# A change to a kernel

A Trainium2 kernel in Tile. Each change is traced through the code before it is run; then its result is given, and at the end why.

## The inputs

From the reference program:

~~~python
D_MODEL = 2048
BATCH = 1
SEQ = 256
DEPTH = 2
N_A_LAYERS = DEPTH // 2
N_B_LAYERS = DEPTH - N_A_LAYERS
RWKV_HEAD_DIM = 64
RWKV_HEADS = D_MODEL // RWKV_HEAD_DIM
DECAY_LORA = max(32, int(round(1.8 * D_MODEL ** 0.5 / 32)) * 32)
AAA_LORA = max(32, int(round(1.8 * D_MODEL ** 0.5 / 32)) * 32)
GATE_LORA = max(32, int(round(0.6 * D_MODEL ** 0.8 / 32)) * 32)
N_MIX = 6
GN_EPS = 64e-5
L2_EPS = 1e-12
HEAD_DIM = 64
N_Q_HEADS = D_MODEL // HEAD_DIM
N_KV_HEADS = max(1, N_Q_HEADS // 8)
Q_PER_KV = N_Q_HEADS // N_KV_HEADS
WINDOW = 128
BLOCK = 128
ROPE_THETA = 10000.0
D_FF = 4 * D_MODEL
RMS_EPS = 1e-6
kernel_name = "yoco_rwkv7_swa_sink_hybrid"
_drawn_inputs = setup_inputs
def setup_inputs(seed: int = 0) -> dict:
    key = jax.random.key(seed)
    ks = list(jax.random.split(key, 40))
    f32 = jnp.float32
    nxt = lambda: ks.pop()
    nrm = lambda shape, scale: jax.random.normal(nxt(), shape, f32) * scale
    D, nA, nB = D_MODEL, N_A_LAYERS, N_B_LAYERS
    H, N = RWKV_HEADS, RWKV_HEAD_DIM
    return {
        "x": nrm((BATCH, SEQ, D), 1.0),
        "a_norm": 1.0 + nrm((nA, D), 0.02),
        "a_mix": jax.random.uniform(nxt(), (nA, N_MIX, D), f32),
        "a_w_rkv": nrm((nA, 3, D, D), D ** -0.5),
        "a_w0": jax.random.uniform(nxt(), (nA, D), f32, -6.0, 0.0),
        "a_w1": nrm((nA, D, DECAY_LORA), D ** -0.5),
        "a_w2": nrm((nA, DECAY_LORA, D), 0.1 * DECAY_LORA ** -0.5),
        "a_a0": nrm((nA, D), 0.5),
        "a_a1": nrm((nA, D, AAA_LORA), D ** -0.5),
        "a_a2": nrm((nA, AAA_LORA, D), 0.1 * AAA_LORA ** -0.5),
        "a_g1": nrm((nA, D, GATE_LORA), D ** -0.5),
        "a_g2": nrm((nA, GATE_LORA, D), GATE_LORA ** -0.5),
        "a_k_k": 0.85 + nrm((nA, D), 0.05),
        "a_k_a": 1.0 + nrm((nA, D), 0.05),
        "a_r_k": nrm((nA, H, N), 0.1),
        "a_ln_x_w": 1.0 + nrm((nA, D), 0.02),
        "a_ln_x_b": nrm((nA, D), 0.02),
        "a_w_out": nrm((nA, D, D), D ** -0.5),
        "mlp_norm": 1.0 + nrm((DEPTH, D), 0.02),
        "mlp_w_up": nrm((DEPTH, D, D_FF), D ** -0.5),
        "mlp_w_down": nrm((DEPTH, D_FF, D), D_FF ** -0.5),
        "kv_norm": 1.0 + nrm((D,), 0.02),
        "w_kv": nrm((D, 2 * N_KV_HEADS * HEAD_DIM), D ** -0.5),
        "k_norm": 1.0 + nrm((HEAD_DIM,), 0.02),
        "b_norm": 1.0 + nrm((nB, D), 0.02),
        "b_w_q": nrm((nB, D, N_Q_HEADS * HEAD_DIM), D ** -0.5),
        "b_q_norm": 1.0 + nrm((nB, HEAD_DIM), 0.02),
        "b_sinks": nrm((nB, N_Q_HEADS), 0.5),
        "b_w_o": nrm((nB, N_Q_HEADS * HEAD_DIM, D), (N_Q_HEADS * HEAD_DIM) ** -0.5),
    }
def setup_inputs(seed=0):
    import zlib
    import numpy as np
    out = dict(_drawn_inputs(seed))
    spreads = {}
    factors = {'a_norm': 2.826,
     'a_w1': 8.0,
     'a_w2': 8.0,
     'a_k_k': 2.78,
     'a_ln_x_w': 5.281,
     'a_ln_x_b': 5.145,
     'kv_norm': 8.0,
     'k_norm': 8.0,
     'b_norm': 8.0,
     'b_q_norm': 8.0,
     'b_sinks': 64.0}
    for name, (base, spread) in spreads.items():
        noise = np.random.default_rng([zlib.crc32(name.encode()), seed]).standard_normal(out[name].shape)
        drawn = base * np.exp(spread * noise) if base else spread * noise
        out[name] = __import__('jax').numpy.asarray(drawn.astype(out[name].dtype))
    for name, factor in factors.items():
        out[name] = (out[name] * factor).astype(out[name].dtype)
    return out
~~~

## The kernel

This version passes the check below. Parts that the changes do not touch are left out, as marked.

~~~python
import math
from collections import deque
from itertools import chain
from contextlib import ExitStack
import numpy as np
import concourse.bass as bass
import concourse.tile as tile
from concourse import mybir
F32 = mybir.dt.float32
F32R = mybir.dt.float32r
AF = mybir.ActivationFunctionType
ALU = mybir.AluOpType
AX = mybir.AxisListType
P = 128
T = 256
D = 2048
KT = D // P
NPAIR = 16
NCH = 4
FF = 8192
RMS_EPS = 1e-6
GN_EPS = 64e-5
EM = math.exp(-0.5)
NXA, NXB = 32, 16
F0 = 0.6
F1 = (3.5, 1.5, 2.5, 2.0, 2.0)
FM = 1.2
FS = 1.3
SIDE = 1.2
PH, PR = 6, (5, 8)
PB = dict(acc=2, ps=2, mg=2, y=1, gn=1)
WB = dict(rv=3, bt=2, st=2, sv=2, ta=2, sq=2, ei=2, nr=2, mk=2)
VECS = ["a_norm", "mix0", "mix1", "mix2", "mix3", "mix4", "mix5", "w0", "a0", "k_k", "k_a", "r_k",
        "ln_w", "ln_b", "mlp_norm0", "kv_norm", "b_norm", "mlp_norm1"]
VI = {n: i for i, n in enumerate(VECS)}
def _consts():
    c = {}
    p = np.arange(P)
    c["ident"] = np.eye(P)
    c["hsel"] = p[:, None] // 64 == np.arange(2)[None, :]
    c["bones"] = (p[:, None] // 64 == p[None, :] // 64).astype(np.float32)
    s = p[:, None] % 64
    t = np.arange(64)[None, :]
    c["msc"] = np.concatenate([s <= t, s < t], axis=1)
    c["strict"] = s < t
    c["i64"] = s == t
    for b in (16, 32):
        c[f"off{b}"] = (s // (2 * b) == t // (2 * b)) & (s // b < t // b)
    sm = np.ones((P, NCH, 65))
    sm[:, :, 0] = 0
    c["scan"] = sm.reshape(P, -1)
    return _pack(c)
def _consts2():
    c = {}
    i = np.arange(P)[:, None]
    j = np.arange(P)[None, :]
    neg = -1e30
    own = np.where(j <= i, 0.0, neg)
    prev = np.where(j > i, 0.0, neg)
    c["amask"] = np.concatenate([own, prev, own], axis=1)
    half = 32
    inv = np.power(np.float32(10000.0), -np.arange(half, dtype=np.float32) / np.float32(half)).astype(np.float32)
    ang = np.arange(T, dtype=np.float32)[:, None] * inv[None, :]
    for nm, f in (("cos", np.cos), ("sin", np.sin)):
        v = f(ang.astype(np.float64)).astype(np.float32).reshape(2, P, half).transpose(1, 0, 2)
        c[nm] = v.reshape(P, 64)
    return _pack(c)
def _pack(c):
    at, parts, off = {}, [], 0
    for k, v in c.items():
        v = np.asarray(v, np.float32)
        at[k] = (off, v.shape[1])
        off += v.shape[1]
        parts.append(v)
    return np.ascontiguousarray(np.concatenate(parts, axis=1)), at
CST, CAT = _consts()
CST2, CAT2 = _consts2()
S1W = 7 * T + 4
def s1_views(x):
    def c3(a, w=64):
        return x[:, a:a + NCH * w].rearrange("p (c t) -> p c t", c=NCH)
    bk = x[:, 2 * T:4 * T].rearrange("p (c a t) -> p c a t", c=NCH, a=2)
    return c3(0), c3(T), bk, x[:, 4 * T:5 * T], c3(5 * T, 65), c3(6 * T + 4)
class K:
    def __init__(self, tc, d, out, stop=None, dbg=None):
        self.tc, self.nc, self.d, self.out, self.stop, self.dbg = tc, tc.nc, d, out, stop, dbg or {}
    def c(self, name):
        o, w = CAT[name]
        return self.cst[:, o:o + w]
    def c2(self, name):
        o, w = CAT2[name]
        return self.cst2[:, o:o + w]
    def vec(self, name, kt):
        i = VI[name] * KT + kt
        return self.par[:, i:i + 1]
    def xlt(self, name, dt=F32R, tag="xa"):
        shape = [P, 2, T] if dt == F32R else [P, 512]
        return self.xl.tile(shape, dt, tag=tag, bufs=NXA if tag == "xa" else NXB, name=name)
    def t2(self, tag, name):
        return self.wk.tile([P, 512], F32, tag=tag, bufs=WB[tag], name=name)
    def ps(self, name, tag="ps"):
        return self.pp.tile([P, 512], F32, tag=tag, bufs=PB[tag], name=name)
    def acc(self, name):
        self.nacc += 1
        return self.ps(name, self.acc_tags[self.nacc % len(self.acc_tags)])
    def split(self, raw, q, name):
        nc = self.nc
        src = raw[q // 2][:, (q % 2) * 512:(q % 2 + 1) * 512]
        wh = self.wsp.tile([P, 512], F32R, tag="wh", name=f"wh_{name}")
        wl = self.wsp.tile([P, 512], F32R, tag="wl", name=f"wl_{name}")
        nc.scalar.activation(wh, src, AF.Copy)
        nc.vector.tensor_tensor(wl, src, wh.bitcast(F32), ALU.subtract)
        return wh, wl
    def load(self, src, name):
        raws = []
        for a in range(0, src.shape[1], 1024):
            b = min(a + 1024, src.shape[1])
            raw = self.wraw.tile([P, 1024], F32, tag="raw", name=f"raw_{name}_{a}")
            self.nc.sync.dma_start(raw[:, :b - a], src[:, a:b])
            raws.append(raw)
        return raws
    def gemm_c(self, src, xt, name):
        nc = self.nc
        raw = self.load(src.rearrange("p k c -> p (k c)"), name)
        ps = self.acc(f"ps_{name}")
        for q in range(4):
            wh, wl = self.split(raw, q, f"{name}_{q}")
# ... lines 128 to 134 left out
    def gemm_t(self, srcs, xt, name, evac):
        nc = self.nc
        pss = [self.acc(f"ps_{name}_{t}") for t in range(2)]
        nk = 4 * len(srcs)
        for g, src in enumerate(srcs):
            raw = self.load(src.rearrange("p k c -> p (k c)"), f"{name}_{g}")
            for q in range(4):
                kb = 4 * g + q
                wh, wl = self.split(raw, q, f"{name}_{g}_{q}")
                for t in range(2):
                    tt = slice(t * P, (t + 1) * P)
                    nc.tensor.matmul(pss[t], xt[kb][:, 0, tt], wh, start=(kb == 0), stop=False)
                    nc.tensor.matmul(pss[t], xt[kb][:, 1, tt], wh, start=False, stop=False)
                    nc.tensor.matmul(pss[t], xt[kb][:, 0, tt], wl, start=False, stop=(kb == nk - 1))
        for t in range(2):
            evac(t, pss[t])
    def rsqrt(self, v, n, name):
        y = self.sm.tile([P, n], F32, tag=f"ry{n}", bufs=2, name=f"y_{name}")
        self.nc.gpsimd.tensor_tensor(y, v, self.mhalf[:, :n], ALU.pow)
        return y
    def rstd(self, h, name, vector=False):
        nc = self.nc
        ss = self.sm.tile([P, 2, 4], F32, tag="ss", name=f"ss_{name}")
        for t in range(2):
            for n in range(4):
                on_v = vector and n % 2 == 0
                junk = self.sm.tile([P, 512], mybir.dt.bfloat16, tag="junkv" if on_v else "junk", name=f"junk_{name}{t}{n}")
# ... lines 162 to 166 left out
        v = self.sm.tile([P, 2], F32, tag="ssv", name=f"v_{name}")
# ... lines 168 to 170 left out
    def rstd_row(self, rs, name):
        nc = self.nc
        ps = self.ps(f"rb_{name}")
        for t in range(2):
            dg = self.sm.tile([P, P], F32, tag="dg", name=f"dg_{name}{t}")
            nc.vector.tensor_scalar(dg, self.c("ident"), rs[:, t:t + 1], None, ALU.mult)
            nc.tensor.matmul(ps[:, t * P:(t + 1) * P], self.ones, dg, start=True, stop=True)
        rb = self.sm.tile([P, T], F32, tag="rb", name=f"rbs_{name}")
        nc.scalar.activation(rb, ps[:, :T], AF.Copy)
        return rb
    def xT(self, h, gains, name, tags, banks=("ps",)):
        nc = self.nc
        res = [[] for _ in gains]
        for g in range(KT // 2):
            ps = self.ps(f"xT_{name}{g}", banks[g % len(banks)])
            for jj in range(2):
                kt = 2 * g + jj
# ... lines 188 to 190 left out
            for jj in range(2):
                kt = 2 * g + jj
                src = ps[:, jj * T:(jj + 1) * T]
                for i, gn in enumerate(gains):
                    x = self.xlt(f"x_{name}{i}_{kt}", F32R, tags[i][kt // 8])
                    nc.scalar.activation(x[:, 0, :], src, AF.Copy, scale=self.vec(gn, kt))
                    nc.vector.scalar_tensor_tensor(x[:, 1, :], src, self.vec(gn, kt), x[:, 0, :].bitcast(F32),
                                                   ALU.mult, ALU.subtract)
                    res[i].append(x)
        return res
    def run(self):
        tc, nc, d = self.tc, self.nc, self.d
        with ExitStack() as es:
            self.cp = es.enter_context(tc.tile_pool(name="cp", bufs=1))
            self.xl = es.enter_context(tc.tile_pool(name="xl", bufs=1))
            self.wraw = es.enter_context(tc.tile_pool(name="wraw", bufs=4))
            self.wsp = es.enter_context(tc.tile_pool(name="wsp", bufs=3))
            self.cst = self.cp.tile([P, CST.shape[1]], F32, name="cst")
            self.par = self.cp.tile([P, len(VECS) * KT], F32, name="par")
            self.rowv = self.cp.tile([P, 160], F32, name="rowv")
            self.ones = self.cp.tile([P, P], F32, name="ones")
# ... lines 212 to 216 left out
            self.mhalf = self.cp.tile([P, 8], F32, name="mhalf")
            h = None
            nc.vector.memset(self.mhalf, -0.5)
            self.pp = es.enter_context(tc.tile_pool(name="pp", bufs=1, space=bass.MemoryType.PSUM))
            self.nacc = 0
            for stop, accs, part in (("rwkv", ("acc",), self.rwkv_in_order),
                                     ("mlp0", ("acc", "mg"), lambda h: self.mlp(h, 0, "xa", "xb")),
                                     ("attn", ("acc",), self.attention),
                                     (None, ("acc", "mg"), lambda h: self.mlp(h, 1, "xb", "xa"))):
                self.acc_tags = accs
                with tc.tile_pool(name=f"sm{stop}", bufs=1) as self.sm:
                    h = part(h)
# ... lines 229 to 231 left out
    def store(self, h):
        for t in range(2):
            for n in range(4):
                self.nc.sync.dma_start(self.out[t * P:(t + 1) * P, n * 512:(n + 1) * 512], h[t][n])
    def load_h(self, name, eng):
        h = [[None] * 4 for _ in range(2)]
        for n in range(4):
            for t in range(2):
                h[t][n] = self.xlt(f"{name}{t}{n}", F32)
                eng[t].dma_start(h[t][n], self.d["x"][t * P:(t + 1) * P, n * 512:(n + 1) * 512])
        return h
    def rwkv_in_order(self, h):
        with self.tc.manual_schedule(engines={mybir.EngineType.PE}):
            return self.rwkv()
    def fill(self, us):
        self.due = max(self.due, -2.0) + us
        while self.due > 0 and self.queue:
            c = next(self.queue[0], None)
            if c is None:
                self.queue.popleft()
            else:
                self.due -= c
                self.sdue += c
            while self.sdue > SIDE and self.side:
                self.side.popleft()()
                self.sdue -= SIDE
        if not self.queue:
            self.due = 0.0
    def drain(self, gen):
        for _ in gen:
            pass
    def product(self, src, xt, name, done, bank="acc"):
        nc = self.nc
        src = src.rearrange("p k c -> p (k c)")
        ps = self.ps(f"ps_{name}", bank)
        for q in range(4):
            if q % 2 == 0:
                raw = self.load(src[:, 512 * q:512 * q + 1024], f"{name}_{q}")
            wh, wl = self.split(raw, q % 2, f"{name}_{q}")
            for j in range(4):
# ... lines 272 to 276 left out
                if kt == KT - 1:
                    done(ps)
                yield 0.32
    def rwkv(self):
        tc, nc, d = self.tc, self.nc, self.d
        with ExitStack() as es:
            wk = es.enter_context(tc.tile_pool(name="wk", bufs=1))
            dr = es.enter_context(tc.tile_pool(name="dr", bufs=1, space=bass.MemoryType.DRAM))
            self.wk = wk
            self.queue, self.due, self.ob = deque(), 0.0, {}
            self.side, self.sdue = deque(), 0.0
            self.sp = [dr.tile([2, P, S1W - T], F32, name=f"sp{c}") for c in range(NPAIR // 2)]
            self.za = [dr.tile([64, 32, 64], F32, name=f"za{i}") for i in range(2)]
            self.zx = [dr.tile([4, 32, 32, 64], F32, name=f"zx{i}") for i in range(2)]
            hv = self.cp.tile([P, 4 * KT], F32, name="hv")
            def pv(name):
                i = VI[name] * KT
                return self.par[:, i:i + KT]
            nc.vector.tensor_scalar(hv[:, 0:16], pv("w0"), 0.5, None, ALU.mult)
            nc.vector.tensor_scalar(hv[:, 16:32], pv("a0"), 0.5, None, ALU.mult)
            nc.vector.tensor_scalar(hv[:, 32:48], pv("k_a"), 0.5, None, ALU.mult)
# ... lines 298 to 301 left out
            xn = [None] * KT
            banks = ("acc", "acc", "mg", "mg", "ps", "ps", "y", "gn")
            xps = []
            for g in range(KT // 2):
# ... lines 306 to 312 left out
                for jj in range(2):
                    kt = 2 * g + jj
                    for t in range(2):
                        nc.tensor.transpose(ps[:, jj * T + t * P:jj * T + (t + 1) * P],
                                            x[t][kt // 4][:, (kt % 4) * P:(kt % 4 + 1) * P], self.c("ident"))
                xps.append(ps)
            def lerp(i, kt, dst):
                nc.vector.scalar_tensor_tensor(dst, xn[kt][:, T:], self.vec(f"mix{i}", kt), xn[kt][:, :T],
                                               ALU.mult, ALU.add)
            def lerp_pool(i, kt, dst):
                nc.scalar.activation(dst, xn[kt][:, T:], AF.Copy, scale=self.vec(f"mix{i}", kt))
                nc.gpsimd.tensor_tensor(dst, dst, xn[kt][:, :T], ALU.add)
            def lerp_hl(i, nm, kt, f):
                lf = wk.tile([P, T], F32, tag="lf", bufs=2, name=f"lf{nm}{kt}")
                f(i, kt, lf)
                o = self.xlt(f"l{nm}{kt}")
                nc.scalar.activation(o[:, 0, :], lf, AF.Copy)
                nc.vector.tensor_tensor(o[:, 1, :], lf, o[:, 0, :].bitcast(F32), ALU.subtract)
                return o
            def key_done(s):
                ks = self.t2("rv", f"k_{s}").rearrange("p (j t) -> p j t", j=2)
                return ks, [lambda ps, j=j: self.join(ks[:, j], ps, f"k{2 * s + j}") for j in range(2)]
# ... lines 335 to 337 left out
            for s in range(2):
                kss[s], done = key_done(s)
                for j in range(2):
                    first.append(self.product(d["wrkv"][1, 2 * s + j], xk, f"k{2 * s + j}", done[j], ("acc", "mg")[s]))
            for q in range(4):
                for kt in range(4 * q, 4 * q + 4):
# ... lines 344 to 350 left out
                for gen in first:
                    for j in range(4):
                        next(gen)
            for gen in first:
                self.drain(gen)
            def lora1(i, wname, m, nm, bank, lf_, tags, lfs=None):
                per = 1024 // m // 4 * 4
                groups = [(a, min(a + P, m)) for a in range(0, m, P)]
                ps = self.ps(f"ps_{nm}", bank)
                pss = [ps[:, T * j:T * j + T] for j in range(len(groups))]
                lfs = {} if lfs is None else lfs
                for kt in range(KT):
                    if kt % per == 0:
                        raw = self.load(d[wname][:, kt:kt + per, :].rearrange("p k c -> p (k c)"), f"{nm}{kt}")[0]
                    for k in range(kt, min(kt + 4, KT)):
                        if k not in lfs:
                            lfs[k] = self.t2(tags[k % len(tags)], f"lf{nm}{k}")[:, :T]
                            lf_(i, k, lfs[k])
                    lf = lfs[kt]
                    o = (kt % per) * m
                    for (a, b), ps in zip(groups, pss):
                        nc.tensor.matmul(ps[:b - a], raw[:, o + a:o + b], lf, start=(kt == 0 and a == 0),
                                         stop=(kt == KT - 1), skip_group_check=True)
                    if kt == KT - 1:
                        lora_out[nm] = pss
                    yield 0.43 * len(groups)
            lora_out = {}
            hw = wk.tile([96, T], F32, name="hw")
            ha = wk.tile([96, T], F32, name="ha")
            self.hw, self.ha = hw, ha
            lw_, la_ = (lora1(3, "w1", 96, "w1", "ps", lerp_pool, ("st", "bt")),
                        lora1(4, "a1", 96, "a1", "ps", lerp, ("sv", "mk")))
            for _ in zip(lw_, la_):
                pass
            self.drain(la_)
            nc.scalar.activation(hw, lora_out["w1"][0][:96], AF.Tanh)
            nc.scalar.activation(ha, lora_out["a1"][0][:96], AF.Copy)
            lfg, gt = {}, {}
            def lerp_g(kt):
                if kt % 2 == 0:
                    gt[kt // 2] = self.xlt(f"lg{kt // 2}", F32)
                lfg[kt] = gt[kt // 2][:, kt % 2 * T:kt % 2 * T + T]
                lerp_pool(5, kt, lfg[kt])
            def g_lora():
                yield from lora1(5, "g1", 256, "g1", "acc", None, (), lfg)
                sg = wk.tile([P, 2, T], F32, name="sg")
                for j, gp in enumerate(lora_out["g1"]):
                    nc.scalar.activation(sg[:, j, :], gp, AF.Tanh, scale=0.5)
                nc.vector.tensor_scalar(sg, sg, 0.5, 0.5, ALU.mult, ALU.add)
                self.sg = sg
            def take(gen, n):
                for _ in range(n):
                    c = next(gen, None)
                    if c is None:
                        return
                    yield c
            gl = g_lora()
            zero = self.t2("ei", "zero")
            tc.keep_in_program_order(nc.gpsimd.memset(zero, 0.0))
            for z in self.zx:
                for q in range(4):
                    nc.sync.dma_start(z.rearrange("b r q t -> (b r q t)").rearrange("(a p t) -> a p t", a=4, p=P)[q], zero)
            xr, xv = [None] * KT, [None] * KT
            rvs = {}
            def rv_product(p, i):
                if p not in rvs:
                    rvs[p] = self.t2("rv", f"rv{p}")
                dst = rvs[p][:, :T] if i == 0 else rvs[p][:, T:]
                nm = ("r", "v")[i // 2]
                yield from self.product(d["wrkv"][i, p], (xr, xv)[i // 2], f"{nm}{p}",
                                        lambda ps: self.join(dst, ps, f"{nm}{p}"))
            side = self.key_low(0)
            ats = {}
            merge = chain.from_iterable(self.merges(c, ats) for c in range(8))
            for s in range(8):
                if s < 6:
                    kss[s + 2], done = key_done(s + 2)
                    for j in range(2):
                        self.queue.append(self.product(d["wrkv"][1, 2 * s + 4 + j], xk, f"k{2 * s + 4 + j}", done[j]))
                else:
                    self.queue.append(rv_product(s - 6, 0))
                    self.queue.append(take(gl, (8, 9)[s - 6]))
                if s == 0:
                    for kt in range(KT):
                        self.side.append(lambda kt=kt: xr.__setitem__(kt, lerp_hl(0, "r", kt, lerp)))
                if s == 6:
                    for kt in range(KT):
                        self.side.append(lambda kt=kt: lerp_g(kt))
                    for kt in range(4):
                        self.side.popleft()()
                    for kt in range(KT):
                        self.side.append(lambda kt=kt: xv.__setitem__(kt, lerp_hl(2, "v", kt, lerp_pool)))
                ks = kss.pop(s)
                side2 = self.key_norm(2 * s, ks, side)
                self.fill(F1[0])
                side3 = self.key_mid(2 * s, ks, side2)
                self.fill(F1[1])
                if s > 3:
                    next(merge)
                self.fill(F1[2])
                self.key_high(2 * s, side3, ats)
                if s > 3:
                    next(merge)
                if s < 7:
                    side = self.key_low(2 * s + 2)
                self.fill(F1[3])
                if s > 2:
                    next(merge)
                self.fill(F1[4])
                if s > 2:
                    next(merge)
                self.fill(100.0)
                if s % 2:
                    with tc.high_priority():
                        self.substitute(s // 2)
            stream = deque([(0, 2), (1, 2)] + [(p, i) for p in range(2, NPAIR) for i in (0, 2)])
            zs = []
            h = [[None] * 4 for _ in range(2)]
            ready = set()
            def products():
                while stream:
                    p, i = stream.popleft()
                    yield from rv_product(p, i)
                    if i == 2:
                        ready.add(p)
            def need(p):
                while p not in ready:
                    next(gp, None)
            gp = products()
            self.queue.append(gp)
            def merge_steps(n):
                for _ in range(n):
                    next(merge)
                    self.fill(FM)
            while self.side:
                self.side.popleft()()
            merge_steps(6)
            need(0)
            st = {0: self.prep_load(0)}
            for _ in self.prep(0, rvs[0], st[0]):
                self.fill(1.0)
            wo = {}
            def wo0():
                yield from self.wout_part(0, zs, wo)
            for p in range(NPAIR):
                if p in (1, 2):
                    merge_steps(4)
                if p == 13:
                    self.queue.append(wo0())
                extra = deque([(2, self.bonus(p, rvs[p], st[p]))])
                if p > 0:
                    extra.append((PH, self.post_pe(p - 1, post, zs)))
                if p + 1 < NPAIR:
                    st[p + 1] = self.prep_load(p + 1)
                    need(p + 1)
                    pr = self.prep(p + 1, rvs[p + 1], st[p + 1])
                    extra = deque(sorted([*extra, *((k, pr) for k in PR)], key=lambda e: e[0]))
                left = len(stream) * 5.1 + 18.0
                hop = [0]
                target = (left / (NPAIR - p) + 4.0) / 11
                def hopf():
                    hop[0] += 1
                    t = target
                    while extra and extra[0][0] <= hop[0]:
                        g = extra.popleft()[1]
                        t -= next(g, 0.0)
                    if t > 0:
                        self.fill(t)
                yps = self.chain(p, st.pop(p), hopf)
                while extra:
                    next(extra.popleft()[1], None)
                post = self.post(p, yps, self.ob[p])
            self.acc_tags = ("mg",)
            w1 = self.wout_part(1, zs, wo)
            for _ in range(8):
                next(w1)
            self.drain(self.post_pe(NPAIR - 1, post, zs))
            self.fill(100.0)
            self.drain(w1)
            def evac_n(n):
                def evac(t, ps):
                    xr = self.t2("rv", f"xr{t}{n}")
                    nc.scalar.dma_start(xr, d["x"][t * P:(t + 1) * P, n * 512:(n + 1) * 512])
                    h[t][n] = self.xlt(f"h{t}{n}", F32, "xa")
                    nc.vector.tensor_tensor(h[t][n], xr, ps, ALU.add)
                return evac
            for n in range(2):
                for t in range(2):
                    evac_n(n)(t, wo[n][t])
            self.acc_tags = ("acc", "mg")
            for n in range(2, 4):
                self.gemm_t([d["wout"][g, n] for g in range(4)], zs, f"wo{n}", evac_n(n))
            return h
    def wout_part(self, n, zs, out):
        nc, d = self.nc, self.d
        pss = [self.acc(f"ps_wo{n}_{t}") for t in range(2)]
        out[n] = pss
        for g in range(4):
            raw = self.load(d["wout"][g, n].rearrange("p k c -> p (k c)"), f"wo{n}_{g}")
            for q in range(4):
                kb = 4 * g + q
                wh, wl = self.split(raw, q, f"wo{n}_{g}_{q}")
                while len(zs) <= kb:
                    yield 100.0
                for t in range(2):
                    tt = slice(t * P, (t + 1) * P)
                    nc.tensor.matmul(pss[t], zs[kb][:, 0, tt], wh, start=(kb == 0), stop=False)
                    nc.tensor.matmul(pss[t], zs[kb][:, 1, tt], wh, start=False, stop=False)
                    nc.tensor.matmul(pss[t], zs[kb][:, 0, tt], wl, start=False, stop=(kb == KT - 1))
                    yield 0.64
    def join(self, dst, ps, name):
        nc = self.nc
        lo = self.wk.tile([P, T], F32, tag="lo", bufs=2, name=f"lo_{name}")
        nc.scalar.activation(lo, ps[:, T:], AF.Copy)
        nc.vector.tensor_tensor(dst, ps[:, :T], lo, ALU.add)
    def pair2(self, tag, name):
        return self.t2(tag, name).rearrange("p (j t) -> p j t", j=2)
    def key_low(self, p):
        nc, d, wk = self.nc, self.d, self.wk
        J = range(2)
        pd = wk.tile([P, 2, NCH, 65], F32, tag="pd", bufs=1, name=f"pd{p}")
        nc.gpsimd.memset(pd[:, :, :, 0:1], 0.0)
        ta = self.pair2("ta", f"ta{p}")
        for j in J:
            q = p + j
            lw = wk.tile([P, 2 * P], F32, tag="lw", bufs=2, name=f"lw2_{q}")[:96]
            nc.scalar.dma_start(lw, d["wa2"][q].rearrange("k a c -> k (a c)"))
            ps = self.ps(f"wa{q}")
            nc.tensor.matmul(ps[:, :T], lw[:, :P], self.hw, start=True, stop=True)
            nc.tensor.matmul(ps[:, T:], lw[:, P:], self.ha, start=True, stop=True)
            nc.scalar.activation(pd[:, j, :, 1:], self.c4(ps[:, :T]), AF.Tanh, bias=self.hv[:, q:q + 1], scale=0.5)
            nc.scalar.activation(ta[:, j], ps[:, T:], AF.Tanh, bias=self.hv[:, 16 + q:17 + q], scale=0.5)
        nc.vector.tensor_scalar(pd[:, :, :, 1:], pd[:, :, :, 1:], 1.0, None, ALU.add)
        for j in J:
            x = pd[:, j].rearrange("p c t -> p (c t)")
            nc.vector.tensor_tensor_scan(x, self.c("scan"), x, 0.0, ALU.mult, ALU.add)
        return pd, ta
    def c4(self, x):
        return x.rearrange("p (c t) -> p c t", c=NCH)
    def key_norm(self, p, k, side):
        nc = self.nc
        J = range(2)
        pd, ta = side
        sq = self.pair2("sq", f"sq{p}")
        for j in J:
            nc.scalar.activation(sq[:, j], k[:, j], AF.Square, scale=self.vec("k_k", p + j))
        self.fill(FS)
        pn = self.ps(f"ss{p}", "y")
        for t in range(2):
            for j in J:
                o = (t * 2 + j) * 2
                nc.tensor.matmul(pn[:, o:o + 2], sq[:, j, t * P:(t + 1) * P], self.c("hsel"), start=True, stop=True)
        v8 = self.sm.tile([P, 8], F32, tag="v8", bufs=2, name=f"v8_{p}")
        nc.vector.tensor_scalar(v8, pn[:, :8], 1e-24, None, ALU.max)
        rn = self.rsqrt(v8, 8, f"kn{p}")
        R = self.t2("nr", f"R{p}").rearrange("p (a h e) -> p a h e", a=4, h=2)
        nc.scalar.activation(R.rearrange("p a h e -> p (a h) e"), rn.unsqueeze(2).broadcast_to([P, 8, 64]), AF.Copy,
                             scale=-1.0)
        S1 = [self.wk.tile([P, S1W], F32, tag="S1", bufs=2, name=f"S1_{p + j}") for j in J]
        V = [s1_views(x) for x in S1]
        for j in J:
            nc.scalar.activation(V[j][4], pd[:, j], AF.Exp, scale=-0.5 * EM)
        Ei = self.pair2("ei", f"ei{p}")
        nc.scalar.activation(Ei.rearrange("p j (c t) -> p j c t", c=NCH), pd[:, :, :, 1:], AF.Exp, scale=0.5 * EM)
        for j in J:
            kp = V[j][3]
            nc.gpsimd.tensor_scalar(kp, ta[:, j], self.hv[:, 32 + p + j:33 + p + j],
                                    self.hv[:, 48 + p + j:49 + p + j], ALU.mult, ALU.add)
            nc.gpsimd.tensor_tensor(kp, k[:, j], kp, ALU.mult)
            for h, sl in enumerate((slice(0, 64), slice(64, 128))):
                nc.gpsimd.tensor_tensor(V[j][2][sl, :, 1 - h, :], self.c4(kp)[sl], self.c4(Ei[:, j])[sl], ALU.mult)
        return R, S1, V, ta, Ei, sq
    def key_mid(self, p, k, side):
        nc = self.nc
        J = range(2)
        R, S1, V, ta, Ei, sq = side
        pb = self.ps(f"nb{p}", "gn").rearrange("p (j t) -> p j t", j=2)
        for t in range(2):
            for j in J:
                nc.tensor.transpose(pb[:, j, t * P:(t + 1) * P], R[:, t * 2 + j].rearrange("p h e -> p (h e)"),
                                    self.c("ident"))
# ... lines 632 to 643 left out
    def key_high(self, p, V, ats):
        nc, wk = self.nc, self.wk
        H = [slice(0, 64), slice(64, 128)]
        for j in range(2):
            q = p + j
            _, A, BK, _, _, _ = V[j]
# ... lines 650 to 653 left out
            AT = wk.tile([P, NCH, 64], F32, tag="t1", bufs=10, name=f"AT{q}")
# ... lines 655 to 681 left out
    def merges(self, c, ats):
        nc = self.nc
        H = [slice(0, 64), slice(64, 128)]
        g, i0 = c // 2, c % 2 * 2
        def two(tag, nm):
            x = self.t2(tag, f"{nm}{c}")
            return x, x.rearrange("p (i c t) -> p i c t", i=2, c=NCH)
        tx, ty = ("st", "bt") if c < 5 else ("sq", "nr")
        X, XT = two(tx, "X"), two(tx, "XT")
# ... lines 691 to 696 left out
        for b in (16, 32):
            o = two("mk", f"mk{b}_")
            for i in range(2):
                nc.gpsimd.tensor_tensor(o[1][:, i], ats[2 * c + i],
                                        self.c(f"off{b}").unsqueeze(1).broadcast_to([P, NCH, 64]), ALU.mult)
            off.append(o[1])
        def mm(nm, L, R):
            ps = self.ps(f"{nm}{c}", "mg")
            p4 = ps.rearrange("p (i c t) -> p i c t", i=2, c=NCH)
            for i in range(2):
                for k in range(NCH):
                    for h in range(2):
                        nc.tensor.matmul(p4[H[h], i, k, :], L[H[h], i, k, :], R[H[h], i, k, :], start=True, stop=True)
            return ps
        YX, YT = two(ty, "YX"), two(ty, "YT")
        Q = two("sv", "Q16")
        nc.scalar.activation(Q[0], mm("p16_", off[0], X[1]), AF.Copy)
        yield 1.3
        nc.vector.tensor_tensor(YX[0], mm("x16_", XT[1], Q[1]), X[0], ALU.add)
        nc.vector.tensor_tensor(YT[0], mm("xt16_", Q[1], XT[1]), XT[0], ALU.add)
        yield 2.6
        Q = two("sv", "Q32")
        nc.scalar.activation(Q[0], mm("p32_", off[1], YX[1]), AF.Copy)
        yield 1.3
        nc.vector.tensor_tensor(YT[0], mm("xt32_", Q[1], YT[1]), YT[0], ALU.add)
        nc.sync.dma_start(self.sp[c][:, :, S1W - 2 * T:].rearrange("i p t -> p i t"),
                          YT[0].rearrange("p (i t) -> p i t", i=2))
        yield 1.3
    def prep_load(self, p):
        S1 = self.wk.tile([P, S1W], F32, tag="S1", bufs=2, name=f"S1b_{p}")
        self.nc.sync.dma_start(S1[:, T:], self.sp[p // 2][p % 2])
        return {"S1": S1}
    def prep(self, p, rv, st):
        nc, wk = self.nc, self.wk
        S1 = st["S1"]
        R, A, BK, kp, E, XT = s1_views(S1)
        RA = S1[:, :2 * T].rearrange("p (a c t) -> p c a t", a=2, c=NCH)
        H = [slice(0, 64), slice(64, 128)]
        r, v = rv[:, :T], rv[:, T:]
        nc.vector.tensor_tensor(R, self.c4(r), E[:, :, 1:], ALU.mult)
        SC = [[None] * NCH for _ in range(2)]
        msc = self.c("msc")
        pss = [self.ps(f"sc{p}{h}").rearrange("p (c t) -> p c t", c=NCH) for h in range(2)]
        for c in range(NCH):
            for h in range(2):
                nc.tensor.matmul(pss[h][:, c, :], BK[H[h], c].rearrange("p a t -> p (a t)"), RA[H[h], c],
                                 start=True, stop=True)
        for a in (0, 2):
            for h in range(2):
                x = wk.tile([P, 2, P], F32, tag="t1", bufs=10, name=f"SC{p}{h}{a}")
                nc.vector.tensor_tensor(x, pss[h][:, a:a + 2], msc.unsqueeze(1).broadcast_to([P, 2, P]), ALU.mult)
                nc.gpsimd.tensor_copy(x[H[h], :, 64:], A[H[h], a:a + 2])
                SC[h][a], SC[h][a + 1] = x[:, 0], x[:, 1]
        yield 1.75
        kr = [H[1], H[0]]
        idh = [self.c("ident")[x, x] for x in H]
        ST = self.t2("st", f"ST{p}").rearrange("p (c h t) -> p c h t", c=NCH, h=2)
        SV = self.t2("sv", f"SV{p}").rearrange("p (c h t) -> p c h t", c=NCH, h=2)
        BT = self.t2("bt", f"BT{p}").rearrange("p (h c t) -> p h c t", c=NCH, h=2)
        pss = [self.ps(f"bt{p}{h}").rearrange("p (c t) -> p c t", t=64) for h in range(2)]
        for c in range(NCH):
            for h in range(2):
                nc.tensor.transpose(pss[h][:, c, :], BK[H[h], c].rearrange("p a t -> p (a t)"), idh[h])
            nc.tensor.transpose(pss[0][:, 4 + c, :], rv[H[0], T - 64 + 64 * c:T + 64 + 64 * c], idh[0])
            nc.tensor.transpose(pss[1][:64, 4 + c, :], v[H[1], 64 * c:64 * c + 64], idh[1])
        for h in range(2):
            nc.scalar.activation(ST[kr[h], :, h, :], pss[h][kr[h], 4:8, :], AF.Copy)
            nc.scalar.activation(BT[:, h], pss[h][:, :4, :], AF.Copy)
            nc.gpsimd.tensor_copy(SV[kr[h], :, h, :], ST[kr[h], :, h, :])
        st.update(R=R, E=E, XT=XT, SC=SC, ST=ST, SV=SV, BT=BT)
        yield 0.9
    def bonus(self, p, rv, st):
        nc = self.nc
        r, v = rv[:, :T], rv[:, T:]
        ob = self.t2("ei", f"ob{p}")
        self.ob[p] = ob
        bv = ob[:, T:]
        nc.vector.scalar_tensor_tensor(bv, r, self.vec("r_k", p), s1_views(st["S1"])[3], ALU.mult, ALU.mult)
        bps = self.ps(f"bon{p}")
        nc.tensor.matmul(bps[:, :T], self.c("bones"), bv, start=True, stop=True)
        nc.vector.tensor_tensor(bv, bps[:, :T], v, ALU.mult)
        yield 0.43
    def chain(self, p, st, hop):
        nc, wk = self.nc, self.wk
        H = [slice(0, 64), slice(64, 128)]
        kr = [H[1], H[0]]
        R, E, XT, SC, ST, SV, BT = (st[n] for n in ("R", "E", "XT", "SC", "ST", "SV", "BT"))
        yps = self.ps(f"y{p}", "y")
        for c in range(NCH):
            first = c == 0
            g = self.ps(f"g{p}{c}", "mg")
            for h in range(2):
                if first:
                    nc.tensor.matmul(g[H[h], :64], SC[h][c][kr[h], 64:], SV[kr[h], c, h, :], start=True, stop=True)
                else:
                    nc.tensor.matmul(g[H[h], :64], SC[h][c][:, 64:], SV[:, c, h, :], start=True, stop=True)
            G = wk.tile([P, 64], F32, tag="G", bufs=2, name=f"G{p}{c}")
            nc.vector.tensor_copy(G, g[:, :64])
            ys = [yps[H[h], c * 64:(c + 1) * 64] for h in range(2)]
            if not first:
                for h in range(2):
                    nc.tensor.matmul(ys[h], R[H[h], c, :], SV[H[h], c, h, :], start=True, stop=False)
            hop()
            sap = self.ps(f"sa{p}{c}", "mg")
            for h in range(2):
                nc.tensor.matmul(sap[H[h], :64], XT[H[h], c, :], G[H[h]], start=True, stop=True)
            nc.vector.tensor_copy(ST[H[0], c, 0, :], sap[H[0], :64])
            nc.vector.tensor_copy(ST[H[1], c, 1, :], sap[H[1], :64])
            hop()
            if c < NCH - 1:
                sp = self.ps(f"sp{p}{c}", "mg")
                for h in range(2):
                    nc.tensor.matmul(sp[H[h], :64], BT[:, h, c, :], ST[:, c, h, :], start=True, stop=True)
                for h in range(2):
                    eC = E[H[h], c, 64:65]
                    Sn = SV[H[h], c + 1, h, :]
                    if first:
                        nc.vector.tensor_scalar(Sn, sp[H[h], :64], eC, None, ALU.mult)
                    else:
                        nc.vector.scalar_tensor_tensor(Sn, sp[H[h], :64], eC, Se[H[h]], ALU.mult, ALU.add)
                if c < NCH - 2:
                    Se = wk.tile([P, 64], F32, tag="Se", bufs=2, name=f"Se{p}{c}")
                    for h in range(2):
                        nc.gpsimd.tensor_scalar(Se[H[h]], SV[H[h], c + 1, h, :], E[H[h], c + 1, 64:65], None, ALU.mult)
            for h in range(2):
                nc.tensor.matmul(ys[h], SC[h][c][:, :64], ST[:, c, h, :], start=first, stop=True)
            if c < NCH - 1:
                hop()
        return yps
    def post(self, p, yps, ob):
        nc, wk = self.nc, self.wk
        y3 = self.c4(yps[:, :T])
        mu = wk.tile([P, NCH], F32, tag="mu", name=f"mu{p}")
        nc.vector.tensor_reduce(mu, y3, AX.X, ALU.add)
        nc.vector.tensor_scalar(mu, mu, 1.0 / 64, None, ALU.mult)
        ya = self.t2("ta", f"y{p}").rearrange("p (a c t) -> p a c t", a=2, c=NCH)
        yc, ysq = ya[:, 0], ya[:, 1]
        nc.vector.tensor_tensor(yc, y3, mu.unsqueeze(2).broadcast_to([P, NCH, 64]), ALU.subtract)
        nc.gpsimd.tensor_tensor(ysq, yc, yc, ALU.mult)
        var = wk.tile([P, NCH], F32, tag="var", name=f"var{p}")
        nc.vector.tensor_reduce(var, ysq, AX.X, ALU.add)
        nc.vector.tensor_scalar(var, var, 1.0 / 64, GN_EPS, ALU.mult, ALU.add)
        ry = self.rsqrt(var, NCH, f"gn{p}")
        nc.vector.tensor_tensor(yc, yc, ry.unsqueeze(2).broadcast_to([P, NCH, 64]), ALU.mult)
        lg = wk.tile([P, 2 * P], F32, tag="lw", bufs=2, name=f"lg2_{p}")
        nc.scalar.dma_start(lg, self.d["g2"][p].rearrange("p a c -> p (a c)"))
        return yc, lg, ob
    def post_pe(self, p, post, zs):
        nc = self.nc
        yc, lg, ob = post
        H = [slice(0, 64), slice(64, 128)]
        o, bv = ob[:, :T], ob[:, T:]
        ps = self.ps(f"yt{p}", "gn")
        yt, gp = ps[:, :T], ps[:, T:]
        for j in range(2):
            nc.tensor.matmul(gp, lg[:, j * P:(j + 1) * P], self.sg[:, j, :], start=(j == 0), stop=(j == 1))
        for c in range(NCH):
            for h in range(2):
                nc.tensor.matmul(yt[H[h], c * 64:(c + 1) * 64], yc[H[h], c, :], self.c("ident")[H[h], H[h]],
                                 start=True, stop=True)
        nc.scalar.activation(o, yt, AF.Identity, bias=self.vec("ln_b", p), scale=self.vec("ln_w", p))
        nc.gpsimd.tensor_tensor(o, o, bv, ALU.add)
        nc.vector.tensor_tensor(o, gp, o, ALU.mult)
        zt = self.xlt(f"z_{p}", F32R, "xb")
        nc.scalar.activation(zt[:, 0, :], o, AF.Copy)
        nc.vector.tensor_tensor(zt[:, 1, :], o, zt[:, 0, :].bitcast(F32), ALU.subtract)
        zs.append(zt)
        yield 1.8
    def mlp(self, h, layer, xtag, htag):
        tc, nc, d = self.tc, self.nc, self.d
        with ExitStack() as es:
            mp = es.enter_context(tc.tile_pool(name=f"mlp{layer}", bufs=3))
            xt = self.xT(h, [f"mlp_norm{layer}"], f"m{layer}", [(xtag, xtag)])[0]
            rb = self.rstd_row(self.rstd(h, f"m{layer}"), f"m{layer}")
            for c in range(4):
                hid = []
                for f in range(16):
                    ff = 16 * c + f
                    ps = self.gemm_c(d["up"][layer, ff], xt, f"u{layer}_{ff}")
                    u = mp.tile([P, T], F32, tag="u", name=f"u{layer}_{ff}")
                    w = mp.tile([P, T], F32, tag="w", name=f"w{layer}_{ff}")
# ... lines 878 to 883 left out
                    nc.gpsimd.tensor_tensor(hx[:, 1, :], w, hx[:, 0, :].bitcast(F32), ALU.subtract)
                    hid.append(hx)
                for n in range(4):
                    def evac(t, ps, n=n):
                        nc.vector.tensor_tensor(h[t][n], h[t][n], ps, ALU.add)
                    self.gemm_t([d["down"][layer, 4 * c + g, n] for g in range(4)], hid, f"d{layer}_{c}{n}", evac)
        return h
    def attention(self, h):
        tc, nc, d = self.tc, self.nc, self.d
        with ExitStack() as es:
            ap = es.enter_context(tc.tile_pool(name="ap", bufs=1))
            a2 = es.enter_context(tc.tile_pool(name="a2", bufs=2))
            self.cst2 = ap.tile([P, CST2.shape[1]], F32, name="cst2")
# ... lines 897 to 900 left out
            for nm, o in (("k", 0), ("q", 64)):
                g = self.rowv[:, o:o + 64]
                for t in range(2):
                    cs = self.c2("cos")[:, t * 32:(t + 1) * 32]
                    sn = self.c2("sin")[:, t * 32:(t + 1) * 32]
                    tb = ap.tile([P, 2, 64], F32, name=f"tab_{nm}{t}")
# ... lines 907 to 911 left out
            def norm_rope(src, nh, t, nm, dst, name):
                sq = a2.tile([P, 512], F32, tag="sq", name=f"sq_{name}")[:, :nh * 64]
                s3 = src.rearrange("p (h e) -> p h e", e=64)
                nc.scalar.activation(sq, src, AF.Square)
                v = self.sm.tile([P, nh], F32, tag=f"qv{nh}", bufs=2, name=f"qv_{name}")
# ... lines 917 to 928 left out
            vs = [ap.tile([P, T], F32, name=f"v_{t}") for t in range(2)]
            kT = [ap.tile([P, T], F32, name=f"kT_{g}") for g in range(4)]
            def kv_evac(t, ps):
                kv = a2.tile([P, 512], F32, tag="q", name=f"k_{t}")
                k = kv[:, :T]
                nc.scalar.activation(k, ps[:, :T], AF.Copy, scale=rs[:, t:t + 1])
                nc.scalar.activation(vs[t], ps[:, T:], AF.Copy, scale=rs[:, t:t + 1])
                kd = a2.tile([P, 4, 2, 64], F32, tag="qr", name=f"kd_{t}")
                norm_rope(k, 4, t, "k", [kd[:, :, 0, :], kd[:, :, 1, :]], f"k{t}")
                ps = self.ps(f"kT{t}", "y")
                for g in range(4):
                    nc.tensor.transpose(ps[:, g * P:(g + 1) * P], kd[:, g].rearrange("p a e -> p (a e)"), self.c("ident"))
                for g in range(4):
                    nc.scalar.activation(kT[g][:, t * P:(t + 1) * P], ps[:, g * P:(g + 1) * P], AF.Copy)
# ... lines 943 to 945 left out
            def project(n):
                qT = a2.tile([P, 4, T], F32, tag="qT", bufs=3, name=f"qT{n}")
                def q_evac(t, ps):
                    q = a2.tile([P, 512], F32, tag="q", name=f"q{n}{t}")
                    nc.scalar.activation(q, ps, AF.Copy, scale=rs[:, t:t + 1])
                    qr = a2.tile([P, 512], F32, tag="qr", name=f"qr{n}{t}")
                    norm_rope(q, 8, t, "q", [qr.rearrange("p (h e) -> p h e", e=64)], f"q{n}{t}")
                    ps = self.ps(f"qT{n}{t}", "y")
                    for j in range(4):
                        nc.tensor.transpose(ps[:, j * P:(j + 1) * P], qr[:, j * P:(j + 1) * P], self.c("ident"))
                    nc.scalar.activation(qT[:, :, t * P:(t + 1) * P], ps.rearrange("p (j t) -> p j t", j=4), AF.Copy)
                self.gemm_t([d["wq"][g, n] for g in range(4)], xq, f"q{n}", q_evac)
                qTs.append(qT)
            def attend(n):
                for j in range(4):
# ... lines 961 to 970 left out
                    nc.vector.tensor_tensor(x[:, 1, :], ops[:, :T], x[:, 0, :].bitcast(F32), ALU.subtract)
                    oT.append(x)
            project(0)
            for n in range(4):
# ... lines 975 to 977 left out
            for n in range(4):
                def evac(t, ps, n=n):
                    nc.vector.tensor_tensor(h[t][n], h[t][n], ps, ALU.add)
                self.gemm_t([d["wo"][g, n] for g in range(4)], oT, f"o{n}", evac)
        return h
    def softmax(self, a2, qT, kT, a):
        nc = self.nc
        sl = (slice(0, P), slice(P, 384))
        mx, ng, den, es = (self.sm.tile([P, 2, 2], F32, tag=n, bufs=2, name=f"{n}{a}")
# ... lines 987 to 990 left out
        for i in range(2):
# ... lines 992 to 995 left out
            s = a2.tile([P, 384], F32, tag="s", bufs=4, name=f"s{a + i}")
            for t in range(2):
                nc.vector.tensor_tensor_reduce(s[:, sl[t]], ps[:, sl[t]], am[:, sl[t]], 0.125, sink[:, i:i + 1],
                                               ALU.add, ALU.max, mx[:, i, t:t + 1])
            ss.append(s)
        nc.vector.tensor_scalar(ng, mx, -1.0, None, ALU.mult)
        nc.vector.tensor_tensor(es, sink.unsqueeze(2).broadcast_to([P, 2, 2]), mx, ALU.subtract)
# ... lines 1003 to 1010 left out
        for i in range(2):
            for t in range(2):
                nc.vector.tensor_scalar(ss[i][:, sl[t]], ss[i][:, sl[t]], den[:, i, t:t + 1], None, ALU.mult)
            pt = self.ps(f"pt{a + i}", "mg")
            for k in range(3):
                nc.tensor.transpose(pt[:, k * P:(k + 1) * P], ss[i][:, k * P:(k + 1) * P], self.c("ident"))
            r = a2.tile([P, 384], F32, tag="pt", bufs=4, name=f"pts{a + i}")
            nc.scalar.activation(r, pt[:, :384], AF.Copy)
            res.append(r)
        return res
def _layout(i):
# ... lines 1022 to 1026 left out
    r = {"x": ac(a["x"].reshape(T, D)), "cst": CST, "cst2": CST2}
    r["par"] = ac(np.stack(vec).reshape(len(VECS), KT, P).transpose(2, 0, 1).reshape(P, -1))
    row = np.concatenate([a["k_norm"], a["b_q_norm"][0], a["b_sinks"][0]])
    r["rowv"] = ac(np.broadcast_to(row, (P, row.size)))
    for n, k in (("w1", "a_w1"), ("a1", "a_a1"), ("g1", "a_g1")):
        w = a[k][0]
        r[n] = ac(w.reshape(KT, P, -1).transpose(1, 0, 2))
# ... lines 1034 to 1036 left out
    def cols(w):
        n, k, m = w.shape
        return ac(w.reshape(n, KT, P, m // P, P).transpose(0, 3, 2, 1, 4))
    def rows(w):
        k, m = w.shape[-2:]
        w = w.reshape(-1, k // 512, 4, P, m // 512, 512).transpose(0, 1, 4, 3, 2, 5)
        return ac(w)
    r["wrkv"] = cols(a["a_w_rkv"][0])
    r["up"] = cols(a["mlp_w_up"])
    r["down"] = rows(a["mlp_w_down"])
    for n, k in (("wout", "a_w_out"), ("wq", "b_w_q"), ("wo", "b_w_o")):
        r[n] = rows(a[k])[0]
    r["wkv"] = rows(a["w_kv"])[0]
    return r
def build(arrays, stop=None):
    import concourse.bacc as bacc
    nc = bacc.Bacc("TRN2", target_bir_lowering=False, num_devices=1)
    d = {n: nc.dram_tensor(f"in_{n}", list(a.shape), F32, kind="ExternalInput").ap() for n, a in arrays.items()}
    out = nc.dram_tensor("out_0", (T, D), F32, kind="ExternalOutput").ap()
    with tile.TileContext(nc, schedule_with_timeline_sim=True) as tc:
        K(tc, d, out, stop).run()
    return nc
def kernel(**inputs):
    from concourse.bass_utils import run_bass_kernel_spmd
    arrays = _layout(inputs)
    nc = build(arrays)
    r = run_bass_kernel_spmd(nc, [{f"in_{n}": a for n, a in arrays.items()}], core_ids=[0])
    return r.results[0]["out_0"].reshape(1, T, D)
~~~

## The check

Each version is built for the chip and then run in the instruction-level simulator with its race detector on. The run must end, and the outputs must be finite and agree with the reference within bounds. A version can fail by a data race, a semaphore race, a deadlock, NaN or inf, wrong values, a read of memory that it has not written, or a refusal by the build. The simulator fills memory that was never written with NaN and refuses most reads of bytes that still belong to an earlier tile. Tile gives a tile its slot at its first write; tiles of one tag take their slots in the order in which the code first writes them, while other ready work may be reordered; a deadlock over slots is found when the kernel is built. The race detector takes semaphore waits and drains, with what follows from them, as order. Queue order serves between TensorE's matmuls and transposes, except in the row-tile case below; on another engine it does not order a compute instruction's write after an earlier compute instruction's read, whatever the distance. It also counts as data races, when nothing orders them, two engines on one PSUM bank and 32-partition quadrant, reads included; two matmuls from different row tiles of one tiling mode into one bank and quadrant; and two Pool instructions in which different Q7 cores both read or both write the same 16 partitions, the cores being counted from each operand's start partition. A wait on an engine's compute instruction covers its earlier compute instructions. Most reads of SBUF or PSUM bytes last written under another tensor's name are refused, padding included.

## Change 1, to the kernel above

~~~diff
--- before.py
+++ after.py
@@ -27,6 +27,7 @@
 FM = 1.2
 FS = 1.3
 SIDE = 1.2
+LW = 26.0
 PH, PR = 6, (5, 8)
 PB = dict(acc=2, ps=2, mg=2, y=1, gn=1)
 WB = dict(rv=3, bt=2, st=2, sv=2, ta=2, sq=2, ei=2, nr=2, mk=2)
@@ -490,13 +491,12 @@
             for _ in self.prep(0, rvs[0], st[0]):
                 self.fill(1.0)
             wo = {}
-            def wo0():
-                yield from self.wout_part(0, zs, wo)
+            w0, w1 = self.wout_part(0, zs, wo, "acc"), self.wout_part(1, zs, wo, "ps")
             for p in range(NPAIR):
                 if p in (1, 2):
                     merge_steps(4)
                 if p == 13:
-                    self.queue.append(wo0())
+                    self.queue.append(take(w0, 28))
                 extra = deque([(2, self.bonus(p, rvs[p], st[p]))])
                 if p > 0:
                     extra.append((PH, self.post_pe(p - 1, post, zs)))
@@ -505,7 +505,7 @@
                     need(p + 1)
                     pr = self.prep(p + 1, rvs[p + 1], st[p + 1])
                     extra = deque(sorted([*extra, *((k, pr) for k in PR)], key=lambda e: e[0]))
-                left = len(stream) * 5.1 + 18.0
+                left = len(stream) * 5.1 + LW
                 hop = [0]
                 target = (left / (NPAIR - p) + 4.0) / 11
                 def hopf():
@@ -519,14 +519,14 @@
                 yps = self.chain(p, st.pop(p), hopf)
                 while extra:
                     next(extra.popleft()[1], None)
+                if p == NPAIR - 2:
+                    self.queue.append(take(w1, 28))
                 post = self.post(p, yps, self.ob[p])
-            self.acc_tags = ("mg",)
-            w1 = self.wout_part(1, zs, wo)
-            for _ in range(8):
-                next(w1)
+            self.fill(100.0)
             self.drain(self.post_pe(NPAIR - 1, post, zs))
-            self.fill(100.0)
-            self.drain(w1)
+            for _ in range(2):
+                for w in (w0, w1):
+                    self.drain(take(w, 2))
             def evac_n(n):
                 def evac(t, ps):
                     xr = self.t2("rv", f"xr{t}{n}")
@@ -541,9 +541,9 @@
             for n in range(2, 4):
                 self.gemm_t([d["wout"][g, n] for g in range(4)], zs, f"wo{n}", evac_n(n))
             return h
-    def wout_part(self, n, zs, out):
+    def wout_part(self, n, zs, out, bank):
         nc, d = self.nc, self.d
-        pss = [self.acc(f"ps_wo{n}_{t}") for t in range(2)]
+        pss = [self.ps(f"ps_wo{n}_{t}", bank) for t in range(2)]
         out[n] = pss
         for g in range(4):
             raw = self.load(d["wout"][g, n].rearrange("p k c -> p (k c)"), f"wo{n}_{g}")
~~~

### Trace

**Step 1. The hunks in order.**
- `LW = 26.0` is a plain constant.
- `wo0` goes. `w0` and `w1` are generators on PSUM tags "acc" and "ps"; `w1` used to be on "mg".
- At p == 13 the queue gets `take(w0, 28)`.
- `left` uses LW (26) in place of 18, so each hop fills more.
- At the end of p == 14 the queue gets `take(w1, 28)`.
- The tail becomes `fill(100.0)`, then `post_pe(15)`, then two rounds of two steps from each generator.
- `wout_part` takes `bank` and allocates with `self.ps(..., bank)`. PB gives "acc" 2 slots and "ps" 2 slots.

**Step 2. Names and step counts.** `take` is defined earlier in `rwkv`, and LW is at module level. `wout_part` yields 0.64 after each (kb, t), so a whole run has 16 × 2 = 32 steps. The split 28 + 2 + 2 = 32 covers all of them, provided no `yield 100.0` uses up one of the 28. Step 28 ends kb = 13, which needs `len(zs)` of 14. `post_pe(13)` appends that entry at hop 6 of p = 14. Whether `w0` gets there earlier depends on the rate, counted in step 4.

**Step 3. Who else uses "ps" after `w1` is queued?** During p = 15 `chain` takes "y" and "mg", and `post_pe(14)` takes "gn". There is no `prep(16)`. `bonus(15)` remains: `bps = self.ps(f"bon{p}")` uses the default tag "ps". It sits in `extra` as `(2, self.bonus(...))`, so it is traced at hop 2. Question: can both `w1` accumulators be written before that? Hop 1 has no extra due, since `extra[0][0]` is 2, so `hopf` goes directly to `self.fill(t)`. The answer depends on how much of `w0` is left then.

**Step 4. The fill budget up to p = 13.** A product takes 16 steps of 0.32, and the stream holds 30 products, 480 steps.
- Before the loop, six fills of 1.2 and two of 1.0 give 9.2, which is 29 steps, leaving due at −0.08. `need(1)` then moves the position to 33 steps outside the budget.
- p = 0: 27 products are left, left = 163.7, target = 1.294. Hop 5 fills nothing because prep costs 1.75. Bonus takes 0.43 and the second prep step 0.9. The fills sum to 11.61, so the position is 70.
- p = 1 adds 4.8 for merges and then 10.04. From p = 1 on, hop 6 fills nothing either (1.8), so a pair's fills are 9 × target − 1.33.
- p = 2: again 4.8, with left = 133.1, then 9.72; position 161.
- p = 3 to 12 give 9.68, 9.98, 9.95, 9.91, 9.87, 9.82, 9.75, 9.66, 9.54 and 9.35. The positions at the ends of p = 8 and p = 12 are 346 and 466. Cumulative fills since p = 0 are about 138.46.
- p = 13: at position 466 all 30 products have been popped, so left = 26, target = 12.667 / 11 = 1.152, and fills are 9.03 (cumulative 147.49). The stream ends at (480 − 33) × 0.32 + 0.08 = 143.12, leaving 4.37 for `w0`, which is 7 steps.

**Step 5. p = 14 for `w0`.** left = 26 over two pairs gives target 17 / 11 = 1.545 and fills of 12.58 (cumulative 160.07). `w0` has then been given 16.95, so 27 steps have run and due is about −0.33. Before hop 6 only four hops of about 1.5 have filled, bringing `w0` to roughly 16 steps (kb 7), and zs then holds 13. After hop 6 it holds 14, enough for kb = 13. No 100.0 yield is met, so the count in step 2 closes well for `w0`.

**Step 6. p = 15, hop 1.** `take(w1, 28)` is now behind `w0`. Target is (26 / 1 + 4) / 11 = 2.727, so due becomes about 2.40.
- `w0` step 28: due 1.76. The next call returns None and `self.queue.popleft()` runs.
- `w1` step 1 (kb 0, t 0): matmuls with `start=(kb == 0)` write `ps_wo1_0`; due 1.12.
- `w1` step 2 (kb 0, t 1): these write `ps_wo1_1`; due 0.48.
- `w1` step 3 (kb 1, t 0): due −0.16, and the fill ends.

Both "ps" slots now belong to `w1`. The outcome would differ only if `w1` got at most one step here, which would take about two more unfinished `w0` steps than were counted. Moving the sum by a step or so does not change it.

**Step 7. p = 15, hop 2.** `bonus(15)` writes `bon15` by `nc.tensor.matmul(bps[:, :T], self.c("bones"), bv, ...)`. It is the third "ps" tile behind two that are alive. A slot comes free only after the last reader of `ps_wo1_0` or `ps_wo1_1`, which is `nc.vector.tensor_tensor(h[t][n], xr, ps, ALU.add)` in `evac_n(1)`. That read needs the matmul with `stop=(kb == KT - 1)`, which is traced after the chain, in `self.drain(take(w, 2))`.

Can the scheduler move `bon15` ahead, or those last matmuls ahead of `bon15`? `rwkv_in_order` holds PE in written order with `manual_schedule(engines={mybir.EngineType.PE})`, and the first writes of one tag follow code order too. So `bon15` waits on the evacuation, the evacuation on the last `w1` matmuls, and those stand behind `bon15` on PE. The cycle is closed. There is a second link: kb = 15 reads `zs[15]`, which comes through `post_pe(15)`, whose `ob` is written by `bonus(15)`.

**Step 8. Remaining places.** `w0` on "acc" is clear: the last products have been joined and freed before its first write, and no other "acc" user comes before evacuation. In the tail, `fill(100.0)` would finish the 28 steps of `w1` (kb ≤ 13, zs at 15), `post_pe(15)` makes the 16th entry, and the last four steps complete each group. Two accumulators sharing banks is not a concern: a "ps" tile is 512 fp32, one whole 2 KiB bank as the Trainium skill's PSUM page gives it, so the `start` of one group clears no bits of another. `evac_n` reads after the full groups.

**Step 9. Weighing.** The left-out lines do not bear on this; `fill`, `hopf`, `bonus` and `wout_part` are printed in full. The only fault found is the slot cycle on tag "ps" at `bon15`. It is fixed by trace order and holds on every schedule, and it is expected to appear at build time as a deadlock over slots.

Verdict before the run: it deadlocks (chance of passing: 5 in 100).

### Result

The version deadlocked.

~~~text
DeadlockException: Deadlock detected!
Tile xr01_8182 (needed by I-8183, InstDMACopy from kernel.py::533) is waiting for a slot of tag 'rv' of pool 'wk' (bufs=3); all of that tag's slots are held by rv15_7119, xr00_8174, xr10_8178.
Tile wh_wo1_1_0_7923 (needed by I-7925, InstActivation from kernel.py::112) is waiting for a slot of tag 'wh' of pool 'wsp' (bufs=3); all of that tag's slots are held by wh_wo1_0_1_7869, wh_wo1_0_2_7889, wh_wo1_0_3_7899.
Tile bon15_7883 (needed by I-7884, InstMatmult from kernel.py::776) is waiting for a slot of tag 'ps' of pool 'pp' (bufs=2); all of that tag's slots are held by ps_wo1_0_7853, ps_wo1_1_7854.
Tile raw_wo1_2_1024_7977 (needed by I-7978, InstDMACopy from kernel.py::120) is waiting for a slot of tag 'raw' of pool 'wraw' (bufs=4); all of that tag's slots are held by raw_wo0_3_1024_7804, raw_wo1_1_0_7919, raw_wo1_1_1024_7921, raw_wo1_2_0_7975.
If the tiles on a line above must be live at the same time, raise bufs= for their tag or give some of them another tag.
  line 1062, in kernel: nc = build(arrays)
  line 1056, in build: with tile.TileContext(nc, schedule_with_timeline_sim=True) as tc:
~~~

## Trying a fix

Step 7 found it: `bon15_7883`, tag 'ps', bufs=2, waits behind `ps_wo1_0_7853` and `ps_wo1_1_7854`. The bonus product of the last pair needs a bank that `w1` does not hold; "gn" is idle there between `post_pe(13)` and `post_pe(14)`. The 'rv', 'wh' and 'raw' lines follow.

~~~diff
--- before.py
+++ after.py
@@ -773,5 +773,5 @@
         bv = ob[:, T:]
         nc.vector.scalar_tensor_tensor(bv, r, self.vec("r_k", p), s1_views(st["S1"])[3], ALU.mult, ALU.mult)
-        bps = self.ps(f"bon{p}")
+        bps = self.ps(f"bon{p}", "gn" if p == NPAIR - 1 else "ps")
         nc.tensor.matmul(bps[:, :T], self.c("bones"), bv, start=True, stop=True)
         nc.vector.tensor_tensor(bv, bps[:, :T], v, ALU.mult)
~~~

The "gn" slot frees once pair 13's output is evacuated, and that needs no later PE work. `bon15` is read by one vector multiply before `yt14` takes the slot at hop 6. The parked generators hold at most two of four raw slots, and no wh or wl slot that still awaits a matmul. By hop 5 all 28 steps of `w1` find their zs entries. The risk left is a second fault in the new tail. Chance of passing: 88 in 100.

The patched version passed the check.

The run confirms that `bon15` on "gn" cures the deadlock and that the new tail passes; the patched version was not run on a chip. The whole change stays. The patch adds one wait: `yt14` now takes the "gn" slot only after the reader of `bon15`. "mg" looks usable too, untested. Of "By hop 5 all 28 steps of `w1` find their zs entries": by count about 20 of the steps have run by then, and the 14 entries that all 28 need exist before hop 1.

## Why change 1 failed

The deciding rule is that first writes of a tag follow code order and that a slot returns only after its tile's last use. It comes from the check's text and the message. Before the change the second pair of accumulators sat on "mg" and was created after the last chain, so no bonus product was traced between its first write and its evacuation.

On a chip. The build stops while the instructions are being ordered, so no program exists and nothing reaches a chip.

The trace in hindsight. The forecast was right, by the true cause. Steps 6 and 7 decided it, and they hold. Two harmless slips: step 4's 9.98 for p = 4 comes to 9.97, and step 8 has the tail's `fill(100.0)` finish `w1`'s 28 steps. Hops 1 to 8 of pair 15 fill 8 × 2.727 − 0.43 − 1.8 = 19.59, and with due at −0.33 that covers the 0.64 left for `w0` and the 17.92 of `w1`, so in the patched version the queue is empty before the tail. Recounted: 11 hops per pair, position 466 after pair 12, 7 then 27 `w0` steps, target 30 / 11 = 2.727, and due ending near −0.16 all hold.

The result settles the narrow doubt in step 6. `wh_wo1_0_1_7869` precedes `bon15_7883` and is still held, which fits three steps exactly: kb 1 split and used for t = 0, with t = 1 stuck. The yields of `product` and `wout_part` that these counts use are printed.

To carry over. When long-lived tiles can fill all the slots of a tag, find every later tile of that tag that is first written before their last use. It is a deadlock if that last use depends on the later tile, through data or through an engine held in program order. Where generators interleave, count their steps to see which tile the code writes first.
